# A change to a kernel

A Trainium2 kernel in Tile. Each change is traced through the code before it is run; then its result is given, and at the end why.

## The inputs

From the reference program:

~~~python
D_MODEL = 1024
BATCH = 1
SEQ = 512
DEPTH = 2
RET_WIDTH = D_MODEL // 2
RET_HEAD_DIM = 64
RET_HEADS = RET_WIDTH // RET_HEAD_DIM
DIFF_WIDTH = D_MODEL - RET_WIDTH
DIFF_HEAD_DIM = 64
DIFF_V_DIM = 2 * DIFF_HEAD_DIM
DIFF_HEADS = DIFF_WIDTH // DIFF_V_DIM
MIX_WIDTH = RET_WIDTH + DIFF_WIDTH
D_IN_PROJ = 4 * RET_WIDTH + 3 * DIFF_WIDTH
D_FF = -(-8 * D_MODEL // (3 * 256)) * 256
CHUNK = 128
Q_BLOCK = 128
EPS = 1e-6
CTX_LEN = 256
GRID_W = 64
N_MIXERS = 3
HEAD_DIM = 64
N_HEADS = D_MODEL // HEAD_DIM
N_KV_HEADS = max(1, N_HEADS // 4)
NA_WIN_H = 8
NA_WIN_W = 16
NA_QCOLS = 16
NA_KCOLS = NA_QCOLS + NA_WIN_W
SWA_RADIUS = 128
ROPE_THETA = 10000.0
D_FF_2 = ((8 * D_MODEL // 3 + 127) // 128) * 128
CONV_W = 3
RMS_EPS = 1e-6
NEG_INF = -1e30
N_LAYERS_NA = (DEPTH + N_MIXERS - 1) // N_MIXERS
N_LAYERS_SWA = (DEPTH + N_MIXERS - 2) // N_MIXERS
N_LAYERS_GA = (DEPTH + N_MIXERS - 3) // N_MIXERS
_drawn_inputs = setup_inputs
def setup_inputs(seed=0):
    out = dict(first_inputs(seed))
    for name, value in second_inputs(seed + 1).items():
        if name != "x":
            out[name + "_2"] = value
    return out
def setup_inputs(seed=0):
    import zlib
    import numpy as np
    out = dict(_drawn_inputs(seed))
    spreads = {}
    factors = {'ret_norm_g': 4.442,
     'dq_norm_g': 4.166,
     'dk_norm_g': 4.032,
     'lambda_q1': 2.861,
     'diff_norm_g': 3.921,
     'ffn_norm_g': 2.939,
     'ctx_2': 3.268,
     'b_mod_2': 3.475,
     'g_attn_2': 8.0,
     'g_ffn_2': 8.0,
     'na_g_q_2': 8.0,
     'na_g_k_2': 8.0,
     'na_rpb_2': 8.0,
     'swa_g_q_2': 8.0,
     'swa_g_k_2': 21.518,
     'swa_sink_2': 8.0,
     'ffn_conv_b_2': 8.0}
    for name, (base, spread) in spreads.items():
        noise = np.random.default_rng([zlib.crc32(name.encode()), seed]).standard_normal(out[name].shape)
        drawn = base * np.exp(spread * noise) if base else spread * noise
        out[name] = jnp.asarray(drawn.astype(out[name].dtype))
    for name, factor in factors.items():
        out[name] = (out[name] * factor).astype(out[name].dtype)
    return out
~~~

## The kernel

This version passes the check below. Parts that the changes do not touch are left out, as marked.

~~~python
import itertools
import math
from contextlib import ExitStack
import numpy as np
import concourse.bass as bass
import concourse.tile as tile
from concourse import mybir
from concourse.masks import make_identity
F32 = mybir.dt.float32
F32R = mybir.dt.float32r
AF = mybir.ActivationFunctionType
ALU = mybir.AluOpType
AX = mybir.AxisListType
PSUM = bass.MemoryType.PSUM
DRAM = bass.MemoryType.DRAM
P = 128
D = 1024
S = 512
NCTX = 256
NT = S // P
KD = D // P
DFF = 2816
NFF = DFF // P
NU = DFF // 256
EPS = 1e-6
BIG = 1e30
SW = 896
COLS = [("attn_norm_g", 16), ("ffn_norm_g", 16), ("g_attn", 16), ("g_ffn", 16), ("ret_g", 2), ("dq_g", 2),
        ("dk_g", 2), ("df_g", 2), ("na_gq", 1), ("na_gk", 1), ("c2", 16), ("conv_w", 2 * 3 * 44), ("conv_b", 2 * 44)]
ROWS = [("decay_f", 16), ("decay_b", 16), ("lam", 2 * 4 * 64), ("sink", 16), ("swa_gq", 64), ("swa_gk", 64)]
def offsets(parts):
    o, at = {}, 0
    for n, w in parts:
        o[n] = at
        at += w
    return o, at
CO, NCOL = offsets(COLS)
RO, NROW = offsets(ROWS)
TURNS = ("mm", "at", "mm", "at", "mm", "po")
NAS = (3, 3, 3, 3, 3, 3)
FS = (2, 1, 3, 2)
SWS = 0.75
A1P, BB, NMM, NAT, KB, NPT = 6, 6, 3, 2, 4, 3
GROUPS = [range(0, 2), range(2, 5), range(5, 8), range(8, 11)]
RAWB, WB, HB, DUPB, GRP = 3, 4, 7, 1, 3
PB, PTB, QQB, LA, NLA, LA1, LA2, NPB, QB = 8, 3, 8, 1, 1, 1, 2, 4, 4
class Act:
    def __init__(self):
        self.x, self.c = {}, {}
    def at(self, k, t0, n):
        t, o = (self.x, t0) if t0 < S else (self.c, t0 - S)
        h, l = t[k // 2]
        return h[:, k % 2, o:o + n], l[:, k % 2, o:o + n]
class Late:
    def __init__(self, n):
        self.n, self.q = n, []
    def __call__(self, f):
        self.q.append(f)
        if len(self.q) > self.n:
            self.q.pop(0)()
    def flush(self):
        while self.q:
            self.q.pop(0)()
class Fill:
    def __init__(self):
        self.q, self.credit, self.got = [], 0, {}
    def add(self, name, gen):
        self.q.append((name, gen))
    def one(self):
        w = next(self.q[0][1], None)
        if w is None:
            self.q.pop(0)
            return 0
        return w
    def step(self, n):
        self.credit += n
        while self.q and self.credit > 0:
            self.credit -= self.one()
    def need(self, name):
        while any(n == name for n, _ in self.q):
            self.one()
        return self.got.get(name)
class Kern:
    def __init__(self, tc, A, out, upto=None):
        self.tc, self.nc, self.A, self.out, self.upto = tc, tc.nc, A, out, upto
        self.n = 0
        self.back = iter(())
    def nm(self, s):
        self.n += 1
        return f"{s}_{self.n}"
    def t(self, pool, shape, tag, dt=F32, bufs=None):
        kw = {} if bufs is None else {"bufs": bufs}
        return pool.tile(shape, dt, tag=tag, name=self.nm(tag), **kw)
    def pool(self, es, name, bufs=2, side="left"):
        return es.enter_context(self.tc.tile_pool(name=self.nm(name), bufs=bufs, side=side, reuse_waits="tile"))
    def psum(self, es, name, bufs):
        return es.enter_context(self.tc.tile_pool(name=self.nm(name), bufs=bufs, space=PSUM, reuse_waits="tile"))
    def open_psum(self):
        self.pes = ExitStack()
        self.banks = {n: self.psum(self.pes, n, b) for n, b in (("mm", NMM), ("at", NAT), ("tp", 2), ("po", 1))}
        self.tpp = self.banks["tp"]
        self.turn = 0
    def bank(self, name):
        return self.t(self.banks[name], [P, 512], name)
    def alloc(self):
        self.turn += 1
        return self.bank(TURNS[self.turn % len(TURNS)])
    def col(self, name, i):
        o = CO[name] + i
        return self.cols[:, o:o + 1]
    def new_pairs(self, act, pairs, ctx):
        for p in pairs:
            act.x[p] = (self.t(self.H, [P, 2, S], "h", F32R), self.t(self.H, [P, 2, S], "l", F32R))
            if ctx:
                act.c[p] = (self.t(self.HC, [P, 2, NCTX], "hc", F32R), self.t(self.HC, [P, 2, NCTX], "lc", F32R))
    def load_w(self, parts, nk, n, pool=None, bufs=WB):
        nc = self.nc
        if isinstance(parts, tuple):
            return parts
        next(self.back, None)
        raw = self.t(self.wp, [P, 1024], "raw", bufs=RAWB)
        wh, wl = (self.t(pool or self.wp, [P, 1024], x, F32R, bufs=bufs) for x in ("wh", "wl"))
        rv = raw[:, :nk * n].rearrange("p (k n) -> p k n", k=nk)
        for p0, pn, c0, cn, src in parts:
            nc.sync.dma_start(rv[p0:p0 + pn, :, c0:c0 + cn], src)
        nc.scalar.copy(wh[:, :nk * n], raw[:, :nk * n])
# ... lines 127 to 129 left out
    def wparts(self, w, r0, nk, cols):
        parts, o = [], 0
        for c0, n in cols:
            parts.append((0, P, o, n, w[r0:r0 + nk * P, c0:c0 + n].rearrange("(k p) n -> p k n", p=P)))
            o += n
        return parts
    def wsrcs(self, w, cols, nk, ks=range(KD)):
        ks = list(ks)
        return [(ks[i:i + nk], self.wparts(w, ks[i] * P, nk, cols)) for i in range(0, len(ks), nk)]
    def early(self, srcs, n, pool=None, count=1):
        return [(ks, self.load_w(parts, len(ks), n, pool, count if pool else WB) if i < count else parts) for i, (ks, parts) in enumerate(srcs)]
    def mm3(self, ps, a, b, start, stop):
        mm = self.nc.tensor.matmul
        mm(ps, lhsT=a[0], rhs=b[0], start=start, stop=False)
        mm(ps, lhsT=a[0], rhs=b[1], start=False, stop=False)
        mm(ps, lhsT=a[1], rhs=b[0], start=False, stop=stop)
    def gemm_t(self, *a, **kw):
        for _ in self.gemm_t_steps(*a, **kw):
            pass
    def gemm_t_steps(self, act, srcs, n, groups, evac, alloc, pre=None):
        subs = [None] * len(srcs)
        nk = sum(len(ks) for ks, _ in srcs)
        for grp in groups:
            pss = [alloc() for _ in grp]
            cnt = 0
            for si, (ks, parts) in enumerate(srcs):
                if subs[si] is None:
                    subs[si] = self.load_w(parts, len(ks), n)
                    if pre and si == len(srcs) - 1:
                        pre()
                wh, wl = subs[si]
                for gi, i in enumerate(grp):
                    for kk, k in enumerate(ks):
                        self.mm3(pss[gi][:, :n], act.at(k, i * P, P), (wh[:, kk, :], wl[:, kk, :]), cnt + kk == 0, cnt + kk == nk - 1)
                    if si == len(srcs) - 1:
                        evac(i, pss[gi])
                    yield len(ks) * n / 1024
                cnt += len(ks)
    def gemm_f(self, *a, **kw):
        for _ in self.gemm_f_steps(*a, **kw):
            pass
    def gemm_f_steps(self, act, srcs, nf, ranges, evac, alloc, outer=False):
        subs = [None] * len(srcs)
        nk = sum(len(ks) for ks, _ in srcs)
        pss = {}
        for rs in ([[r] for r in ranges] if outer else [ranges]):
            for f in range(nf):
                for r in rs:
                    pss[f, r] = alloc()
            cnt = 0
            for si, (ks, parts) in enumerate(srcs):
                if subs[si] is None:
                    subs[si] = self.load_w(parts, len(ks), nf * P)
                wh, wl = subs[si]
                for f in range(nf):
                    for kk, k in enumerate(ks):
                        w = (wh[:, kk, f * P:(f + 1) * P], wl[:, kk, f * P:(f + 1) * P])
                        for r in rs:
                            self.mm3(pss[f, r][:, :r[1]], w, act.at(k, *r), cnt + kk == 0, cnt + kk == nk - 1)
                    if si == len(srcs) - 1 and rs[-1] == ranges[-1]:
                        evac(f, [(*r, pss[f, r]) for r in sorted(ranges)])
                    yield len(ks) * sum(r[1] for r in rs) / 1024
                cnt += len(ks)
    def pow_rstd(self, dst, v):
        self.nc.gpsimd.tensor_tensor(dst, v, self.mhalf[:, :v.shape[-1]], op=ALU.pow)
    def rstd(self, ss, width, pool):
        nc = self.nc
        v, r = self.t(pool, [P, 8], "rs_v", bufs=4), self.t(pool, [P, 8], "rs_r", bufs=4)
        n = ss.shape[-1]
        nc.vector.tensor_scalar(v[:, :n], ss, 1.0 / width, EPS, op0=ALU.mult, op1=ALU.add)
        self.pow_rstd(r[:, :n], v[:, :n])
        return r[:, :n]
    class Norm:
        def __init__(self, K, act, pool, tpp, nt, gain, shift=None):
            self.K, self.act, self.pool, self.tpp, self.nt, self.gain, self.shift = K, act, pool, tpp, nt, gain, shift
            self.ss = {}
            self.late = Late(NLA)
        def half(self, i, hf, xt):
            K, nc = self.K, self.K.nc
            if i not in self.ss:
                self.ss[i] = K.t(self.pool, [P, 2], "nss", bufs=6)
            jk = K.t(self.pool, [P, 512], "njk", bufs=1)
            nc.scalar.activation(jk, xt[:, 512 * hf:512 * hf + 512], AF.Square, accum_out=self.ss[i][:, hf:hf + 1])
            if hf == 1:
                self.tile(i, xt)
        def tile(self, i, xt):
# ... lines 216 to 224 left out
            self.nt -= 1
            if not self.nt:
                self.late.flush()
        def turn(self, i, xn):
# ... lines 229 to 231 left out
            for hb in range(2):
                ps = K.t(self.tpp, [P, 512], "tp")
                for k in range(4):
                    nc.tensor.transpose(ps[:, k * P:(k + 1) * P], xn[:, (4 * hb + k) * P:(4 * hb + k + 1) * P], K.ident)
                nv = K.t(pool, [P, 4, P], "nv", bufs=3)
                if s is not None and hb == 1:
                    for k in range(4):
                        nc.scalar.activation(nv[:, k, :], ps[:, k * P:(k + 1) * P], AF.Identity, bias=s[:, 4 + k:5 + k], scale=g[:, 4 + k:5 + k])
                else:
                    bc = lambda t: t[:, 4 * hb:4 * hb + 4].unsqueeze(2).to_broadcast([P, 4, P])
                    nc.vector.tensor_tensor(nv, ps.rearrange("p (k t) -> p k t", k=4), bc(g), op=ALU.mult)
                    if s is not None:
                        nc.vector.tensor_tensor(nv, nv, bc(s), op=ALU.add)
                for q in range(2):
# ... lines 246 to 249 left out
    def split(self, hl, v, engine):
        self.nc.scalar.copy(hl[0], v)
        engine.tensor_tensor(hl[1], v, hl[0].bitcast(F32), op=ALU.subtract)
    def split_gain(self, hl, ps, g):
        self.nc.scalar.mul(hl[0], ps, g)
        self.nc.vector.scalar_tensor_tensor(hl[1], ps, g, hl[0].bitcast(F32), op0=ALU.mult, op1=ALU.subtract)
    def head_rstd(self, q, nh, pool, dst):
        nc = self.nc
        sq = self.t(pool, [P, nh * 64], "junk", bufs=1)
        nc.scalar.activation(sq[:, :nh * 64], q, AF.Square)
        v = self.t(pool, [P, 8], "hss", bufs=4)
        nc.vector.tensor_reduce(v[:, :nh], sq[:, :nh * 64].rearrange("p (h d) -> p h d", d=64), axis=AX.X, op=ALU.add)
        nc.vector.tensor_scalar(v[:, :nh], v[:, :nh], 1.0 / 64, EPS, op0=ALU.mult, op1=ALU.add)
        self.pow_rstd(dst, v[:, :nh])
    def scale_heads(self, q, nh, r, engine):
        q3 = q.rearrange("p (h d) -> p h d", d=64)
        engine.tensor_tensor(q3, q3, r.unsqueeze(2).to_broadcast([P, nh, 64]), op=ALU.mult)
    def pair_scores(self, pss, q, k, qs, parts):
        mm = self.nc.tensor.matmul
        kh, kl = k
        for c0, cut in parts:
            for par, ps in enumerate(pss):
                e = slice(64 * par, 64 * par + 64)
                st, h, lo = q[par][:, qs], cut(kh[par]), cut(kl)[e]
                o = ps[:, c0:c0 + math.prod(h.shape[1:])]
                mm(o, lhsT=st, rhs=h, start=True, stop=False)
                mm(o, lhsT=st[e], rhs=lo, start=False, stop=True)
    def stack(self, q, c, ps, g):
        for par, t in enumerate(q):
            e, o = slice(64 * par, 64 * par + 64), slice(64 - 64 * par, 128 - 64 * par)
            ge = g if isinstance(g, float) else g[e]
            self.nc.scalar.mul(t[e, c], ps[e], ge)
            self.nc.vector.scalar_tensor_tensor(t[o, c], ps[e], ge, t[e, c].bitcast(F32), op0=ALU.mult, op1=ALU.subtract)
    def double(self, k, c, ps, g):
        kh, kl = k
        for par, t in enumerate(kh):
            e, o = slice(64 * par, 64 * par + 64), slice(64 - 64 * par, 128 - 64 * par)
            ge = g if isinstance(g, float) else g[e]
            self.nc.scalar.mul(t[e, c], ps[e], ge)
            self.nc.scalar.mul(t[o, c], ps[e], ge)
            self.nc.vector.scalar_tensor_tensor(kl[e, c], ps[e], ge, t[e, c].bitcast(F32), op0=ALU.mult, op1=ALU.subtract)
    def new_stack(self, pool, n, bufs):
        return [self.t(pool, [P, n], "qs", F32R, bufs=bufs) for _ in range(2)]
    def new_double(self, pool, n, bufs, lbufs):
        return [self.t(pool, [P, n], "kh", F32R, bufs=bufs) for _ in range(2)], self.t(pool, [P, n], "kl", F32R, bufs=lbufs)
    def turned(self, tpp, srcs):
        for i0 in range(0, len(srcs), 4):
            ps = self.t(tpp, [P, 512], "tp")
            m = min(4, len(srcs) - i0)
            self.transposes(ps, srcs[i0:i0 + m])
            yield slice(i0 * P, (i0 + m) * P), ps[:, :m * P]
    def transposes(self, ps, srcs):
        for i, s in enumerate(srcs):
            self.nc.tensor.transpose(ps[:, i * P:(i + 1) * P], s, self.ident)
    def setup(self, es):
        nc, tc, A = self.nc, self.tc, self.A
# ... lines 306 to 308 left out
        self.dp = es.enter_context(tc.tile_pool(name="dram", bufs=1, space=DRAM))
# ... lines 310 to 348 left out
        nc, A = self.nc, self.A
        ps = alloc()
# ... lines 351 to 369 left out
    def mod_gain(self, l, m, g, pool, n):
        gains, shifts = [], []
        for r in range(n):
            o = self.t(pool, [P, KD], "mg", bufs=4)
            self.nc.vector.scalar_tensor_tensor(o, self.modT[:, l, m + 1, :, r], 1.0, self.cols[:, CO[g] + 8 * l:CO[g] + 8 * l + 8],
                                                op0=ALU.add, op1=ALU.mult)
            gains.append(o)
            shifts.append(self.modT[:, l, m, :, r])
        return gains, shifts
    def gates(self, l, m, pool, n):
        out = []
        for r in range(n):
            t = self.t(pool, [P, D], "gt", bufs=n)
            self.nc.gpsimd.dma_start(t, self.modd[l, r, m * D:(m + 1) * D].partition_broadcast(P))
            out.append(t)
        return out
    def load_x(self, pool, src, nt, tag):
        x = []
        for i in range(nt):
            t = self.t(pool, [P, D], tag, bufs=nt)
            self.nc.sync.dma_start(t, src[i * P:(i + 1) * P, :])
            x.append(t)
        return x
    def adder(self, x, hook=None, gts=None, pool=None):
        nc = self.nc
        def add(i, hf, ps, last):
            xv = x[i][:, 512 * hf:512 * hf + 512]
            if gts is None:
                nc.vector.tensor_tensor(xv, ps, xv, op=ALU.add)
            else:
                t = self.t(pool, [P, 512], "ga", bufs=2)
                nc.vector.tensor_tensor(t, ps, gts[i // NT][:, 512 * hf:512 * hf + 512], op=ALU.mult)
                (nc.vector if last and hf else nc.gpsimd).tensor_tensor(xv, xv, t, op=ALU.add)
            if last and hook:
                hook(i, hf)
        return add
    def proj_out(self, w, mix, rows, pairs, add, order, grp, alloc, pre, then):
        for hf in range(2):
            srcs = [([2 * p, 2 * p + 1], rows(w, p, 512 * hf)) for p in pairs]
            groups = [order[i:i + grp] for i in range(0, len(order), grp)] if hf == 0 else [[i] for i in order]
            self.gemm_t(mix, srcs, 512, groups, lambda i, ps: add(i, hf, ps, True), alloc, then if hf else pre)
    def pair_rows(self, w, p, c0):
        return self.wparts(w, 2 * p * P, 2, [(c0, 512)])
    def grouped_rows(self, w, p, c0):
        pr, g = divmod(2 * p, 4)
        return [(64 * n, 64, 0, 512, w[(2 * pr + n) * 256 + g * 64:(2 * pr + n) * 256 + g * 64 + 128, c0:c0 + 512].rearrange("(k p) n -> p k n", p=64))
                for n in range(2)]
    def down(self, fa, wd, units, add, order, alloc, final, then=None):
        for hf in range(2):
            srcs = [([2 * u, 2 * u + 1], self.wparts(wd, 256 * u, 2, [(512 * hf, 512)])) for u in units]
            groups = [[i] for i in order] if final and hf else [order]
            self.gemm_t(fa, srcs, 512, groups, lambda i, ps: add(i, hf, ps, final), alloc, then if final and hf else None)
    def diff_cols(self, j):
        return [(2048 + 256 * j, 256), (2560 + 256 * j, 256)]
    def na_cols(self, pr):
        return [(P * pr, P), (1024 + P * pr, P), (2048 + P * pr, P)]
    def first_attn(self, l):
        if l < 2:
            return self.early(self.wsrcs(self.A["w_in"][l], self.diff_cols(0), 2), 512)
        if l == 2:
            return self.early(self.wsrcs(self.A["na_w_qkv"], self.na_cols(0), 2), 384)
        return self.early(self.wsrcs(self.A["swa_w_qkv"], [(1024, 512)], 2), 512)
    def attn1(self, l, act, first):
        nc, A = self.nc, self.A
# ... lines 434 to 436 left out
        tpp, alloc = self.tpp, self.alloc
# ... lines 438 to 441 left out
        ALL, TWO, ONE = [range(NT)], [[0, 1], [2, 3]], [[i] for i in range(NT)]
        fill = Fill()
        got = fill.got
        def tform(name, cols, post, groups=TWO, srcs=None):
            got[name] = tl = self.t(ap, [P, NT, 512], "tok", bufs=4)
            yield from self.gemm_t_steps(act, srcs or self.wsrcs(w, cols, 2), 512, groups, lambda i, ps: post(i, tl[:, i, :], ps), alloc)
        def plain(i, dst, ps):
            nc.scalar.copy(dst, ps)
        def silu(i, dst, ps):
            nc.scalar.activation(dst, ps, AF.Silu)
        def normed(i, dst, ps):
            nc.scalar.copy(dst, ps)
            rr = self.t(ap, [P, 8], "rr", bufs=2)
            self.head_rstd(dst, 8, ap, rr)
            self.scale_heads(dst, 8, rr, nc.vector)
        def diff_proj(j, groups=TWO, srcs=None):
            return tform(f"d{j}", self.diff_cols(j), normed, groups, srcs)
# ... lines 459 to 504 left out
        def diff_end(h, dah):
            ps = self.t(tpp, [P, 512], "tp")
            self.transposes(ps, [dah[:, i, :] for i in range(NT)])
            self.split_gain(mix.at(4 + h, 0, S), ps, self.sm[:, 2 + l:3 + l])
        def ret_proj(f):
            q, k = self.new_stack(ap, S, 4), self.new_double(ap, S, 4, 2)
            def ev(f, pl):
                if f == 0:
                    self.double(k, slice(0, S), pl[0][2], 1.0)
                else:
                    self.stack(q, slice(0, S), pl[0][2], 0.125)
            got[f"r{f}"] = q, k
            yield from self.gemm_f_steps(act, self.wsrcs(w, [(P * f, P), (512 + P * f, P)], 4), 2, [(0, 512)], ev, alloc)
# ... lines 518 to 541 left out
        def ret_values(f, i, st, ro, rv, rg):
            for par in range(2):
                nc.tensor.matmul(ro[64 * par:64 * par + 64, :], lhsT=rv[:, i, f * P + 64 * par:f * P + 64 * par + 64], rhs=st[par],
                                 start=i == 0, stop=i == NT - 1)
            if i == NT - 1:
                late(lambda: ret_end(f, ro, rg))
# ... lines 548 to 559 left out
        def ret_out(f, y):
            ps = self.t(tpp, [P, 512], "tp")
            self.transposes(ps, [y[:, i, :] for i in range(NT)])
            self.split_gain(mix.at(f, 0, S), ps, self.col("ret_g", l))
# ... lines 564 to 579 left out
    def ffn1(self, l, x, act, ap, add, first, mid, then):
        nc, A, tpp, alloc = self.nc, self.A, self.tpp, self.alloc
        wg, wu, wd = A["w_gate"][l], A["w_up"][l], A["w_down"][l]
        self.back = itertools.chain.from_iterable(self.mod_piece(l, m, ap, alloc, tpp) for m in range(6))
        for units in GROUPS:
# ... lines 585 to 590 left out
            for u in units:
                sg = {}
                def ev_g(f, pl):
                    sg[f] = self.t(ap, [P, 512], "sg", bufs=4)
                    for t0, n, ps in pl:
                        nc.scalar.activation(sg[f][:, t0:t0 + n], ps[:, :n], AF.Silu)
                def ev_u(f, pl):
                    nc.vector.tensor_tensor(sg[f], pl[0][2], sg[f], op=ALU.mult)
                    self.split(fa.at(2 * u + f, 0, S), sg[f], nc.gpsimd)
                self.gemm_f(act, self.wsrcs(wg, [(256 * u, 256)], 4) if u else first, 2, [(0, 512)] if u else [(0, 384), (384, 128)], ev_g, alloc, u == 0)
                self.new_pairs(fa, [u], False)
                self.gemm_f(act, self.wsrcs(wu, [(256 * u, 256)], 4), 2, [(0, 512)], ev_u, alloc)
            self.down(fa, wd, units, add, list(range(NT)), alloc, units[-1] == NU - 1, then)
    def run(self):
        nc, tc, A = self.nc, self.tc, self.A
        with ExitStack() as top:
            self.setup(top)
            self.open_psum()
            act = Act()
            tpp, alloc = self.tpp, self.alloc
            with ExitStack() as es:
                xp, npool, tpp = self.pool(es, "x0"), self.pool(es, "n"), self.tpp
                x = self.load_x(xp, A["x"], NT, "x")
                self.constants(npool)
                self.new_pairs(act, range(4), False)
                nm = self.Norm(self, act, npool, tpp, NT, [self.cols[:, CO["attn_norm_g"]:CO["attn_norm_g"] + 8]])
                for i in range(NT):
                    for hf in range(2):
                        nm.half(i, hf, x[i])
            first = None
            src = A["x"]
            hces = ExitStack()
            top.enter_context(hces)
            for l in range(2):
                xes = ExitStack()
                mix = self.attn1(l, act, first)
                xp, npool = self.pool(xes, "x"), self.pool(xes, "n")
                x, firsts = [], []
                act = Act()
                self.new_pairs(act, range(4), False)
                nm = self.Norm(self, act, npool, tpp, NT, [self.cols[:, CO["ffn_norm_g"] + 8 * l:CO["ffn_norm_g"] + 8 * l + 8]])
                self.proj_out(A["w_out"][l], mix, self.pair_rows, [2, 3, 0, 1], self.adder(x, lambda i, hf: nm.half(i, hf, x[i])),
                              list(range(NT)), NT, alloc, lambda: x.extend(self.load_x(xp, src, NT, "x")),
                              lambda: firsts.append(self.early(self.wsrcs(A["w_gate"][l], [(0, 256)], 4), 256, npool, 2)))
                with ExitStack() as fes:
                    ap = self.pool(fes, "f")
                    nxt = Act()
                    state = {}
                    def hook(i, hf):
                        if not state:
                            self.new_pairs(nxt, range(4), False)
                            if l == 0:
                                state["n"] = self.Norm(self, nxt, npool, tpp, NT, [self.cols[:, CO["attn_norm_g"] + 8:CO["attn_norm_g"] + 16]])
                            else:
                                state["n"] = self.Norm(self, nxt, npool, tpp, NT, *self.mod_gain(0, 0, "g_attn", npool, 1))
                        if hf == 1:
                            nc.sync.dma_start(self.xs[i * P:(i + 1) * P, :], x[i])
                        state["n"].half(i, hf, x[i])
                    if l == 1:
                        self.HC = self.pool(hces, "HC", HB, "right")
                    def context():
                        for p in range(4):
                            nxt.c[p] = (self.t(self.HC, [P, 2, NCTX], "hc", F32R), self.t(self.HC, [P, 2, NCTX], "lc", F32R))
                        cx = self.load_x(ap, A["ctx"], 2, "cx")
                        cn = self.Norm(self, nxt, npool, tpp, 2, *self.mod_gain(0, 0, "g_attn", npool, 2))
                        for i in range(2):
                            for hf in range(2):
                                cn.half(NT + i, hf, cx[i])
                    self.ffn1(l, x, act, ap, self.adder(x, hook), firsts.pop(), context if l == 1 else None,
                              lambda: firsts.append(self.first_attn(l + 1)))
                    first = firsts.pop()
                    act = nxt
                    src = self.xs
                    if l == 1 and self.upto == 1:
                        for i in range(NT):
                            nc.sync.dma_start(self.out[i * P:(i + 1) * P, :], x[i])
                xes.close()
            if self.upto == 1:
                self.pes.close()
                return
            self.block2(act, hces, first)
            self.pes.close()
    def normalise(self, ap, p, sm):
        nc = self.nc
        rec = self.t(ap, [P, 1], "rec", bufs=4)
        nc.vector.reciprocal(rec, sm)
        nc.vector.tensor_scalar(p, p, rec, None, op0=ALU.mult)
    def window(self, braw, off):
        return bass.AP(braw.tensor, braw.offset + off, [list(braw.ap[0]), [31, 8], [1, 32]])
    def na(self, act, first):
        nc, A = self.nc, self.A
        w = A["na_w_qkv"]
        aes = ExitStack()
        ap = self.pool(aes, "na", 2, "right")
        tpp, alloc = self.tpp, lambda: self.bank("mm")
        KCS, VAR = (0, 8, 24, 32), (0, 1, 1, 2)
        mix = Act()
        mask = self.t(ap, [P, 3, 32], "mask", bufs=1)
        nc.gpsimd.dma_start(mask, A["namask"])
        vd = self.t(self.dp, [8, S, P], "vd")
        groups = [(4,), (5,), (0,), (1,), (2,), (3,)]
        late = Late(LA2)
        fill = Fill()
        def unit(pr):
            qk = [self.t(ap, [P, 3, 384], "qk", bufs=3) for _ in range(2)]
            vb = self.t(ap, [P, 4, 2, P], "vb")
            fill.got[pr] = qk, vb
            def ev(i, ps):
                dst = qk[i // 3][:, i % 3, :]
                nc.scalar.copy(dst, ps[:, :384])
                if i < NT:
                    nc.sync.dma_start(vd[pr, i * P:(i + 1) * P, :], dst[:, 256:])
                rr = self.t(ap, [P, 4], "rr", bufs=2)
                self.head_rstd(dst[:, :256], 4, ap, rr)
                self.scale_heads(dst[:, :256], 4, rr, nc.vector)
            yield from self.gemm_t_steps(act, self.wsrcs(w, self.na_cols(pr), 2) if pr else first, 384, groups, ev, alloc)
            v4 = vd[pr].rearrange("(r c) f -> r c f", c=64)
            for c in range(4):
                for kt in range(2):
                    nc.sync.dma_start(vb[:, c, kt, :], v4[4 * kt:4 * kt + 4, KCS[c]:KCS[c] + 32, :])
        def prepare(pr, qk):
            q, k = self.new_stack(ap, 768, QB), self.new_double(ap, 768, KB, 1)
            ps = self.t(tpp, [P, 512], "tp")
            for i in range(NT):
                o = ps.rearrange("p (c r w) -> p r c w", c=4, w=16)[:, 2 * i:2 * i + 2]
                nc.tensor.transpose(o, qk[i // 3][:, i % 3, :P], self.ident)
            self.stack(q, slice(0, 512), ps, self.sm[:, 4:5])
            for c, ps in self.turned(tpp, [qk[i // 3][:, i % 3, P:256] for i in range(6)]):
                self.double(k, c, ps, self.col("na_gk", 0))
            for c, ps in self.turned(tpp, [qk[1][:, 1 + i, :P] for i in range(2)]):
                self.stack(q, slice(512, 768), ps, self.sm[:, 4:5])
            bias = []
            for par in range(2):
                braw = self.t(ap, [P, 265], "braw", bufs=1)
                nc.sync.dma_start(braw, A["rpb"][2 * pr + par])
                bb = []
                for v, off in enumerate((16, 8, 0)):
                    t = self.t(ap, [P, 8, 32], "bias", bufs=BB)
                    nc.gpsimd.tensor_tensor(t, mask[:, v, :].unsqueeze(1).to_broadcast([P, 8, 32]), self.window(braw, off), op=ALU.subtract)
                    bb.append(t)
                bias.append(bb)
            return q, k, bias
        def scores(c, q, k, bias):
            pss = [self.bank("at") for _ in range(2)]
            win = lambda t: t[:, :512].rearrange("p (r c) -> p r c", c=64)[:, :, KCS[c]:KCS[c] + 32]
            self.pair_scores(pss, q, k, slice(c * P, (c + 1) * P), [(256, lambda t: t[:, 512:]), (0, win)])
            return [softmax(ps, bias[par][VAR[c]]) for par, ps in enumerate(pss)]
        def softmax(ps, bias):
            mc, nm, sm = (self.t(ap, [P, 1], x, bufs=4) for x in ("mc", "nm", "sums"))
            nc.vector.tensor_reduce(mc, ps[:, 256:], axis=AX.X, op=ALU.min)
            nc.vector.tensor_tensor_reduce(out=ps[:, :256], in0=ps[:, :256], in1=bias.rearrange("p r w -> p (r w)"),
                                           scale=1.0, scalar=mc, op0=ALU.add, op1=ALU.min, accum_out=nm)
            p = self.t(ap, [P, 512], "p", bufs=NPB)
            nc.scalar.activation(p, ps, AF.Exp, scale=-1.0, bias=nm, accum_out=sm)
            self.normalise(ap, p, sm)
            return p
        def turned(srcs):
            (_, tp), = self.turned(tpp, srcs)
            pt = self.t(ap, [P, 512], "pt", bufs=NPT)
            nc.scalar.copy(pt, tp)
            return pt
        def values(pr, c, ps, po, qk, vb):
            pts = [turned([p[:, kt * P:(kt + 1) * P] for kt in range(4)]) for p in ps]
            pov = po.rearrange("p (r c w) -> p c r w", c=4, w=16)
            for kt in range(4):
                for par in range(2):
                    d = slice(64 * par, 64 * par + 64)
                    vs = vb[:, c, kt, d] if kt < 2 else qk[1][:, kt - 1, 256 + 64 * par:320 + 64 * par]
                    nc.tensor.matmul(pov[d, c], lhsT=vs, rhs=pts[par][:, kt * P:(kt + 1) * P], start=kt == 0, stop=kt == 3)
            if c == 3:
                split_out(pr, 0, S, po)
        def split_out(pr, t0, n, po):
            m = mix.at(pr, t0, n)
            nc.scalar.copy(m[0], po[:, :n])
            nc.vector.tensor_tensor(m[1], po[:, :n], m[0].bitcast(F32), op=ALU.subtract)
        def ctx_scores(q, k):
            pss = [self.bank("at") for _ in range(2)]
            for i in range(2):
                self.pair_scores(pss, q, k, slice(512 + i * P, 512 + (i + 1) * P), [(256 * i, lambda t: t[:, 512:])])
            return [ctx_softmax(ps) for ps in pss]
        def ctx_softmax(ps):
            nm, sm = (self.t(ap, [P, 2], x, bufs=2) for x in ("nm2", "sums2"))
            nc.vector.tensor_reduce(nm, ps.rearrange("p (i k) -> p i k", i=2), axis=AX.X, op=ALU.min)
            p = self.t(ap, [P, 512], "p", bufs=NPB)
            for i in range(2):
                nc.scalar.activation(p[:, 256 * i:256 * i + 256], ps[:, 256 * i:256 * i + 256], AF.Exp, scale=-1.0, bias=nm[:, i:i + 1], accum_out=sm[:, i:i + 1])
            rec = self.t(ap, [P, 2], "rec2")
            nc.vector.reciprocal(rec, sm)
            for i in range(2):
                nc.vector.tensor_scalar(p[:, 256 * i:256 * i + 256], p[:, 256 * i:256 * i + 256], rec[:, i:i + 1], None, op0=ALU.mult)
            return p
        def ctx_values(pr, ps, qk):
            pts = [turned([p[:, 256 * i + P * kt:256 * i + P * kt + P] for kt in range(2) for i in range(2)]) for p in ps]
            po = self.bank("po")
            for kt in range(2):
                for par in range(2):
                    nc.tensor.matmul(po[64 * par:64 * par + 64, :256], lhsT=qk[1][:, 1 + kt, 256 + 64 * par:320 + 64 * par],
                                     rhs=pts[par][:, 256 * kt:256 * kt + 256], start=kt == 0, stop=kt == 1)
            split_out(pr, S, NCTX, po)
        def pair(pr, qk, vb):
            q, k, bias = prepare(pr, qk)
# ... lines 792 to 796 left out
            late(lambda ps=ps: ctx_values(pr, ps, qk))
            po = []
            for c in range(4):
                ps = scores(c, q, k, bias)
                def then(c=c, ps=ps):
                    if not po:
                        po.append(self.bank("po"))
                    values(pr, c, ps, po[0], qk, vb)
                late(then)
                fill.step(NAS[2 + c])
        for pr in range(8):
            fill.add(pr, unit(pr))
        for pr in range(8):
            pair(pr, *fill.need(pr))
        late.flush()
        aes.close()
        return mix
    def conv(self, l, F, pl, pool, W):
        nc = self.nc
        t = self.t(pool, [P, W], "cu", bufs=4)
        cw = lambda tap: self.col("conv_w", (3 * l + tap) * 44 + F)
        stt = lambda o, a, tap: nc.vector.scalar_tensor_tensor(o, a, cw(tap), o, op0=ALU.mult, op1=ALU.add)
        for t0, n, ps in pl:
            nc.scalar.activation(t[:, t0:t0 + n], ps[:, :n], AF.Identity, bias=self.col("conv_b", 44 * l + F), scale=cw(1))
        for j, (t0, n, ps) in enumerate(pl):
            stt(t[:, t0 + 1:t0 + n], ps[:, :n - 1], 0)
            stt(t[:, t0:t0 + n - 1], ps[:, 1:n], 2)
            if j and t0 != S:
                m0, m, before = pl[j - 1]
                stt(t[:, t0:t0 + 1], before[:, m - 1:m], 0)
                stt(t[:, t0 - 1:t0], ps[:, 0:1], 2)
        return t
    def ffn2(self, l, x, act, nt, ap, alloc, add, order, first, mid, then):
        nc, A = self.nc, self.A
        wu, wd = A["ffn_w_up"][l], A["ffn_w_down"][l]
        W = nt * P
        whole = [(0, 512), (512, 256)][:1 + (nt > NT)]
        start = [(512, 256), (0, 512)] if nt > NT else [(0, 384), (384, 128)]
        for units in GROUPS:
            fa = Act()
            for u in units:
                av = {}
                def ev_a(f, pl):
                    av[f] = self.conv(l, 2 * u + f, pl, ap, W)
                def ev_g(f, pl):
                    g = self.conv(l, NFF + 2 * u + f, pl, ap, W)
                    nc.scalar.activation(g, g, AF.Silu)
                    nc.vector.tensor_tensor(g, av[f], g, op=ALU.mult)
                    for t0, n in whole:
                        self.split(fa.at(2 * u + f, t0, n), g[:, t0:t0 + n], nc.gpsimd)
                self.gemm_f(act, self.wsrcs(wu, [(256 * u, 256)], 4) if u else first, 2, whole if u else start, ev_a, alloc, u == 0)
                if u == 0:
                    mid()
                self.new_pairs(fa, [u], nt > NT)
                self.gemm_f(act, self.wsrcs(wu, [(DFF + 256 * u, 256)], 4), 2, whole, ev_g, alloc)
            self.down(fa, wd, units, add, order, alloc, units[-1] == NU - 1, then)
    def swa(self, act, qp, hces, first):
        nc, A = self.nc, self.A
        w = A["swa_w_qkv"]
        kv = self.t(qp, [P, 6, 512], "kv", bufs=1)
        rk = self.t(qp, [P, 6, 4], "rk", bufs=1)
        tab = self.t(qp, [P, 2, 2, NT, 64], "tab", bufs=1)
        rope = self.t(qp, [P, NT, 2, 32], "rt1", bufs=1)
        nc.gpsimd.dma_start(rope, A["rope"])
        cos, sin = rope[:, :, 0, :], rope[:, :, 1, :]
        for j, name in enumerate(("swa_gq", "swa_gk")):
            g1 = self.rows[:, RO[name]:RO[name] + 32].unsqueeze(1).to_broadcast([P, NT, 32])
            g2 = self.rows[:, RO[name] + 32:RO[name] + 64].unsqueeze(1).to_broadcast([P, NT, 32])
            nc.gpsimd.tensor_tensor(tab[:, j, 0, :, 0:32], cos, g1, op=ALU.mult)
            nc.gpsimd.tensor_tensor(tab[:, j, 0, :, 32:64], cos, g2, op=ALU.mult)
            nc.gpsimd.tensor_tensor(tab[:, j, 1, :, 0:32], sin, g2, op=ALU.mult)
            nc.vector.tensor_scalar(tab[:, j, 1, :, 0:32], tab[:, j, 1, :, 0:32], -1.0, None, op0=ALU.mult)
            nc.gpsimd.tensor_tensor(tab[:, j, 1, :, 32:64], sin, g1, op=ALU.mult)
        def rope_apply(v, nh, j, i):
            t1, t2 = (self.t(qp, [P, 8, 64], x, bufs=1)[:, :nh, :] for x in ("rt1", "rt2"))
            bc = lambda t: t.unsqueeze(1).to_broadcast([P, nh, t.shape[-1]])
            nc.vector.tensor_tensor(t1, v, bc(tab[:, j, 0, i, :]), op=ALU.mult)
            nc.gpsimd.tensor_tensor(t2[:, :, 0:32], v[:, :, 32:64], bc(tab[:, j, 1, i, 0:32]), op=ALU.mult)
            nc.gpsimd.tensor_tensor(t2[:, :, 32:64], v[:, :, 0:32], bc(tab[:, j, 1, i, 32:64]), op=ALU.mult)
            nc.vector.tensor_tensor(v, t1, t2, op=ALU.add)
        def ev_kv(i, ps):
            nc.scalar.copy(kv[:, i, :], ps)
            self.head_rstd(kv[:, i, :256], 4, qp, rk[:, i, :])
            k3 = kv[:, i, :256].rearrange("p (h d) -> p h d", d=64)
            if i < NT:
                rope_apply(k3, 4, 1, i)
            else:
                nc.vector.tensor_tensor(k3, k3, self.rows[:, RO["swa_gk"]:RO["swa_gk"] + 64].unsqueeze(1).to_broadcast([P, 4, 64]), op=ALU.mult)
            self.scale_heads(kv[:, i, :256], 4, rk[:, i, :], nc.vector)
        def q_unit(pr, gh):
            q = self.t(qp, [P, NT, 256], "q", bufs=2)
            fill.got[pr, gh] = q
            def ev(i, ps):
                v = q[:, i, :]
                for n in range(2):
                    nc.scalar.copy(v.rearrange("p (g n d) -> p n g d", g=2, n=2)[:, n], ps[:, P * n:P * n + P].rearrange("p (g d) -> p g d", g=2))
                rq = self.t(qp, [P, 4], "rq", bufs=2)
                self.head_rstd(v, 4, qp, rq)
                rope_apply(v.rearrange("p (h d) -> p h d", d=64), 4, 0, i)
                self.scale_heads(v, 4, rq, nc.vector)
            yield from self.gemm_t_steps(act, self.wsrcs(w, [(512 * pr + 256 * n + P * gh, P) for n in range(2)], 4), 256, [[i] for i in range(NT)], ev, lambda: alloc())
        self.gemm_t(act, first, 512, [[i] for i in (4, 5, 0, 1, 2, 3)], ev_kv, self.alloc)
        hces.close()
        mix = Act()
        aes = ExitStack()
        ap = self.pool(aes, "sw", 2, "right")
        mask = self.t(ap, [P, 768], "mask", bufs=1)
        nc.gpsimd.dma_start(mask, A["swmask"])
        def scores(pr, gh, j, k, q, runs, m0):
            ln = sum(P * len(r) for r in runs)
            sums, nm, es_, rec = (self.t(ap, [P, 4], x, bufs=4) for x in ("sums", "nm", "es", "rec"))
            ns = self.nsink[:, 8 * pr:8 * pr + 8].rearrange("p (n h g) -> p h g n", n=2, h=2)[:, gh]
            pb = []
            for g in range(2):
                pss = [self.t(scp, [P, 1024], "sc") for _ in range(2)]
                parts, o = [], 0
                for r in runs:
                    parts.append((o, lambda t, r=r: t[:, r[0] * P:r[-1] * P + P]))
                    o += P * len(r)
                self.pair_scores(pss, q[g], k, slice(j * P, (j + 1) * P), parts)
                for n, ps in enumerate(pss):
                    x = 2 * g + n
                    p = self.t(ap, [P, 640], "p", bufs=PB)
                    nc.vector.tensor_tensor_reduce(out=p[:, :ln], in0=ps[:, :ln], in1=mask[:, m0:m0 + ln], scale=1.0,
                                                   scalar=ns[:, g, n:n + 1], op0=ALU.add, op1=ALU.min, accum_out=nm[:, x:x + 1])
                    nc.scalar.activation(p[:, :ln], p[:, :ln], AF.Exp, scale=-1.0, bias=nm[:, x:x + 1], accum_out=sums[:, x:x + 1])
                    pb.append(p)
            nc.vector.tensor_tensor(es_.rearrange("p (g n) -> p g n", g=2), nm.rearrange("p (g n) -> p g n", g=2), ns, op=ALU.subtract)
            nc.scalar.activation(es_, es_, AF.Exp)
            nc.vector.tensor_tensor(es_, es_, sums, op=ALU.add)
            nc.vector.reciprocal(rec, es_)
            for x in range(4):
                nc.vector.tensor_scalar(pb[x][:, :ln], pb[x][:, :ln], rec[:, x:x + 1], None, op0=ALU.mult)
            return pb
        def values(pr, gh, j, pb, kts):
            po = self.t(tpp, [P, 512], "tp")
            for b, kt in enumerate(kts):
                tp = self.t(tpp, [P, 512], "tp")
                self.transposes(tp, [pb[2 * g + n][:, b * P:(b + 1) * P] for n in range(2) for g in range(2)])
                pt = self.t(ap, [P, 512], "pt", bufs=PTB)
                if b == 1:
                    nc.vector.tensor_copy(pt, tp)
                else:
                    nc.scalar.copy(pt, tp)
                for n in range(2):
                    c0 = 256 + 64 * (2 * pr + n)
                    nc.tensor.matmul(po[64 * n:64 * n + 64, :256], lhsT=kv[:, kt, c0:c0 + 64], rhs=pt[:, 256 * n:256 * n + 256],
                                     start=b == 0, stop=b == len(kts) - 1)
            h, lo = (t[:, :, j * P:(j + 1) * P] for t in mix.x[2 * pr + gh])
            po = po[:, :256].rearrange("p (g q) -> p g q", g=2)
            nc.scalar.copy(h, po)
            nc.vector.tensor_tensor(lo, po, h.bitcast(F32), op=ALU.subtract)
        late = Late(LA)
        turns = [(pr, gh) for pr in range(2) for gh in range(2)]
        fill = Fill()
        for t in turns:
            fill.add(t, q_unit(*t))
        alloc = self.alloc
        fill.need(turns[0])
        self.pes.close()
        es = ExitStack()
        scp, tpp = self.psum(es, "sc", 2), self.psum(es, "tp", 4)
        alloc = lambda: self.t(tpp, [P, 512], "tp")
        for pr, gh in turns:
            qt = fill.need((pr, gh))
            if gh == 0:
                k = self.new_double(ap, 768, 2, 1)
                for c, ps in self.turned(tpp, [kv[:, i, P * pr:P * pr + P] for i in range(6)]):
                    self.double(k, c, ps, 1.0)
            q = []
            for g in range(2):
                q.append(self.new_stack(ap, S, QQB))
                for c, ps in self.turned(tpp, [qt[:, i, P * g:P * g + P] for i in range(NT)]):
                    self.stack(q[g], c, ps, -0.125)
            self.new_pairs(mix, [2 * pr + gh], False)
            for j in range(NT):
                if j == NT - 1:
                    runs, m0 = [[j - 1, j], [4, 5]], 0
                else:
                    runs, m0 = [[4, 5], [j, j + 1]] + ([[j - 1]] if j else []), P
                pb = scores(pr, gh, j, k, q, runs, m0)
                late(lambda pr=pr, gh=gh, j=j, pb=pb, kts=[kt for r in runs for kt in r]: values(pr, gh, j, pb, kts))
                fill.step(SWS)
        late.flush()
        es.close()
        self.open_psum()
        aes.close()
        return mix
    def layer2(self, l, act, hces, first):
        nc, A = self.nc, self.A
        nt = 6 if l == 0 else NT
        order = [4, 5, 0, 1, 2, 3][6 - nt:]
        xes, qes = ExitStack(), ExitStack()
        if l == 0:
            mix = self.na(act, first)
            w, rows = A["na_w_o"], self.pair_rows
        else:
            mix = self.swa(act, self.pool(qes, "q", 2), hces, first)
            w, rows = A["swa_w_o"], self.grouped_rows
        qes.close()
        tpp, alloc = self.tpp, self.alloc
        xp, npool = self.pool(xes, "x"), self.pool(xes, "n")
        x, firsts = [], []
        act = Act()
        self.new_pairs(act, range(4), nt > NT)
        gains = self.mod_gain(l, 3, "g_ffn", npool, 1 + (nt > NT))
        nm = self.Norm(self, act, npool, tpp, nt, *gains)
        with ExitStack() as ges:
            gp = self.pool(ges, "g")
            gts = self.gates(l, 2, gp, 1 + (nt > NT))
            def load():
                x.extend(self.load_x(xp, self.xs, NT, "x"))
                if nt > NT:
                    x.extend(self.load_x(xp, A["ctx"], 2, "cx"))
            self.proj_out(w, mix, rows, range(4), self.adder(x, lambda i, hf: nm.half(i, hf, x[i]), gts, gp), order, 2 if l == 0 else 1, alloc, load,
                          lambda: firsts.append(self.early(self.wsrcs(A["ffn_w_up"][l], [(0, 256)], 4), 256, npool, 1 + l)))
        nxt = Act()
        state = {}
        def hook(i, hf):
            if l == 1:
                nc.sync.dma_start(self.out[i * P:(i + 1) * P, 512 * hf:512 * hf + 512], x[i][:, 512 * hf:512 * hf + 512])
                return
            if not state:
                self.new_pairs(nxt, range(4), True)
                state["n"] = self.Norm(self, nxt, npool, tpp, nt, *self.mod_gain(1, 0, "g_attn", npool, 2))
            if hf == 1 and i < NT:
                nc.sync.dma_start(self.xs[i * P:(i + 1) * P, :], x[i])
            state["n"].half(i, hf, x[i])
        with ExitStack() as fes:
            ap = self.pool(fes, "f")
            gts = []
            self.ffn2(l, x, act, nt, ap, alloc, self.adder(x, hook, gts, ap), order, firsts.pop(),
                      lambda: gts.extend(self.gates(l, 5, ap, 1 + (nt > NT))),
                      lambda: l or firsts.append(self.first_attn(3)))
        xes.close()
        return nxt, firsts.pop() if firsts else None
    def block2(self, act, hces, first):
        act, first = self.layer2(0, act, hces, first)
        self.layer2(1, act, hces, first)
def colvec(v):
    return np.ascontiguousarray(v.reshape(-1, 128).T)
# ... lines 1038 to 1093 left out
def build(nc, A, out, upto=None):
    with tile.TileContext(nc) as tc:
        Kern(tc, A, out, upto).run()
def kernel(**inputs):
    import concourse.bacc as _bacc
    from concourse.bass_utils import run_bass_kernel_spmd as _run
    nc = _bacc.Bacc("TRN2", target_bir_lowering=False, num_devices=1)
    arrays, args = {}, {}
    for n, a in host(inputs).items():
        arrays[f"in_{n}_dram"] = a
        args[n] = nc.dram_tensor(f"in_{n}_dram", a.shape, F32, kind="ExternalInput").ap()
    out = nc.dram_tensor("out_0_dram", (S, D), F32, kind="ExternalOutput").ap()
    build(nc, args, out)
    r = _run(nc, [arrays], core_ids=[0])
    return r.results[0]["out_0_dram"].reshape(1, S, D)
~~~

## The check

Each version is built for the chip and then run in the instruction-level simulator with its race detector on. The run must end, and the outputs must be finite and agree with the reference within bounds. A version can fail by a data race, a semaphore race, a deadlock, NaN or inf, wrong values, a read of memory that it has not written, or a refusal by the build. The simulator fills memory that was never written with NaN and refuses most reads of bytes that still belong to an earlier tile. Tile gives a tile its slot at its first write; tiles of one tag take their slots in the order in which the code first writes them, while other ready work may be reordered; a deadlock over slots is found when the kernel is built.

## Change 1, to the kernel above

~~~diff
--- before.py
+++ after.py
@@ -37,6 +37,7 @@
 CO, NCOL = offsets(COLS)
 RO, NROW = offsets(ROWS)
 TURNS = ("mm", "at", "mm", "at", "mm", "po")
+SWX = "mm"
 NAS = (3, 3, 3, 3, 3, 3)
 FS = (2, 1, 3, 2)
 SWS = 0.75
@@ -851,7 +852,7 @@
                 self.gemm_f(act, self.wsrcs(wu, [(DFF + 256 * u, 256)], 4), 2, whole, ev_g, alloc)
             self.down(fa, wd, units, add, order, alloc, units[-1] == NU - 1, then)
     def swa(self, act, qp, hces, first):
-        nc, A = self.nc, self.A
+        nc, A, tpp = self.nc, self.A, self.tpp
         w = A["swa_w_qkv"]
         kv = self.t(qp, [P, 6, 512], "kv", bufs=1)
         rk = self.t(qp, [P, 6, 4], "rk", bufs=1)
@@ -894,7 +895,7 @@
                 self.head_rstd(v, 4, qp, rq)
                 rope_apply(v.rearrange("p (h d) -> p h d", d=64), 4, 0, i)
                 self.scale_heads(v, 4, rq, nc.vector)
-            yield from self.gemm_t_steps(act, self.wsrcs(w, [(512 * pr + 256 * n + P * gh, P) for n in range(2)], 4), 256, [[i] for i in range(NT)], ev, lambda: alloc())
+            yield from self.gemm_t_steps(act, self.wsrcs(w, [(512 * pr + 256 * n + P * gh, P) for n in range(2)], 4), 256, [[i] for i in range(NT)], ev, lambda: self.bank("mm"))
         self.gemm_t(act, first, 512, [[i] for i in (4, 5, 0, 1, 2, 3)], ev_kv, self.alloc)
         hces.close()
         mix = Act()
@@ -906,19 +907,25 @@
             ln = sum(P * len(r) for r in runs)
             sums, nm, es_, rec = (self.t(ap, [P, 4], x, bufs=4) for x in ("sums", "nm", "es", "rec"))
             ns = self.nsink[:, 8 * pr:8 * pr + 8].rearrange("p (n h g) -> p h g n", n=2, h=2)[:, gh]
+            more = self.bank(SWX) if ln > 512 else None
+            cut = lambda r: lambda t: t[:, r[0] * P:r[-1] * P + P]
             pb = []
             for g in range(2):
-                pss = [self.t(scp, [P, 1024], "sc") for _ in range(2)]
-                parts, o = [], 0
-                for r in runs:
-                    parts.append((o, lambda t, r=r: t[:, r[0] * P:r[-1] * P + P]))
-                    o += P * len(r)
-                self.pair_scores(pss, q[g], k, slice(j * P, (j + 1) * P), parts)
+                pss = [self.bank("at") for _ in range(2)]
+                self.pair_scores(pss, q[g], k, slice(j * P, (j + 1) * P), [(256 * i, cut(r)) for i, r in enumerate(runs[:2])])
+                if more is not None:
+                    mss = [more[:, (2 * g + n) * P:(2 * g + n + 1) * P] for n in range(2)]
+                    self.pair_scores(mss, q[g], k, slice(j * P, (j + 1) * P), [(0, cut(runs[2]))])
                 for n, ps in enumerate(pss):
                     x = 2 * g + n
                     p = self.t(ap, [P, 640], "p", bufs=PB)
-                    nc.vector.tensor_tensor_reduce(out=p[:, :ln], in0=ps[:, :ln], in1=mask[:, m0:m0 + ln], scale=1.0,
-                                                   scalar=ns[:, g, n:n + 1], op0=ALU.add, op1=ALU.min, accum_out=nm[:, x:x + 1])
+                    lead = ns[:, g, n:n + 1]
+                    if more is not None:
+                        nc.vector.tensor_tensor_reduce(out=p[:, 512:], in0=mss[n], in1=mask[:, m0 + 512:m0 + 640], scale=1.0,
+                                                       scalar=lead, op0=ALU.add, op1=ALU.min, accum_out=nm[:, x:x + 1])
+                        lead = nm[:, x:x + 1]
+                    nc.vector.tensor_tensor_reduce(out=p[:, :512], in0=ps, in1=mask[:, m0:m0 + 512], scale=1.0,
+                                                   scalar=lead, op0=ALU.add, op1=ALU.min, accum_out=nm[:, x:x + 1])
                     nc.scalar.activation(p[:, :ln], p[:, :ln], AF.Exp, scale=-1.0, bias=nm[:, x:x + 1], accum_out=sums[:, x:x + 1])
                     pb.append(p)
             nc.vector.tensor_tensor(es_.rearrange("p (g n) -> p g n", g=2), nm.rearrange("p (g n) -> p g n", g=2), ns, op=ALU.subtract)
@@ -929,7 +936,7 @@
                 nc.vector.tensor_scalar(pb[x][:, :ln], pb[x][:, :ln], rec[:, x:x + 1], None, op0=ALU.mult)
             return pb
         def values(pr, gh, j, pb, kts):
-            po = self.t(tpp, [P, 512], "tp")
+            po = self.bank("po")
             for b, kt in enumerate(kts):
                 tp = self.t(tpp, [P, 512], "tp")
                 self.transposes(tp, [pb[2 * g + n][:, b * P:(b + 1) * P] for n in range(2) for g in range(2)])
@@ -951,12 +958,7 @@
         fill = Fill()
         for t in turns:
             fill.add(t, q_unit(*t))
-        alloc = self.alloc
         fill.need(turns[0])
-        self.pes.close()
-        es = ExitStack()
-        scp, tpp = self.psum(es, "sc", 2), self.psum(es, "tp", 4)
-        alloc = lambda: self.t(tpp, [P, 512], "tp")
         for pr, gh in turns:
             qt = fill.need((pr, gh))
             if gh == 0:
@@ -978,8 +980,6 @@
                 late(lambda pr=pr, gh=gh, j=j, pb=pb, kts=[kt for r in runs for kt in r]: values(pr, gh, j, pb, kts))
                 fill.step(SWS)
         late.flush()
-        es.close()
-        self.open_psum()
         aes.close()
         return mix
     def layer2(self, l, act, hces, first):
~~~

### Trace

1. Hunks in order.
- `SWX = "mm"`: new constant naming a PSUM pool.
- `swa` binds `tpp = self.tpp` (tag "tp", 2 banks; formerly a private pool of 4).
- `q_unit` allocates from "mm" (NMM = 3) instead of `alloc()`.
- `scores`: two "at" banks (NAT = 2) of [P, 512] replace the "sc" tiles of [P, 1024]; the third run goes to `more` from "mm"; the reduction is split in two, and the second takes `nm[:, x:x+1]` as scalar.
- `values`: `po` comes from "po" (1 bank).
- The closing of `self.pes`, the "sc"/"tp" pools and the reopening `open_psum()` are removed.

2. Left out in part: `setup`, `constants`, `host` and the tail of `load_w`; the contents of `swmask` and `nsink` are not printed and are unchanged by the diff.

3. PSUM space. `open_psum` holds 3 + 2 + 2 + 1 = 8 banks and stays open until `self.pes.close()` in `run`. No new pool opens. `self.turn` is no longer reset, which only shifts the rotation in `alloc`; after `swa`, `proj_out` uses groups of 1 and `down` groups of 4, and any four consecutive entries of TURNS hold at most 2 "mm", 2 "at", 1 "po". These fit. With the pool boundaries go their waits; each bank is now reused under the per-tile waits of its tag.

4. Shapes per j. j = 0: runs [[4,5],[0,1]], ln 512, m0 128, no `more`. j = 1: [[4,5],[1,2],[0]], ln 640. j = 2: [[4,5],[2,3],[1]], ln 640. j = 3: [[2,3],[4,5]], ln 512, m0 0. `runs[:2]` are always 256 wide, so offsets 0 and 256 equal the old ones and fill the bank. The mask slices `128:640` and `640:768` end at the tile's 768 columns. `cut(r)` binds r at the call. `p[:, 512:]` is 128 wide, as is `mss[n]`; `values` reads block 4 of `p` for the fifth key tile, the same order as before.

5. The split minimum. First reduce: initial value `ns[:, g, n]`, result in `nm[:, x]`. Second: scalar `nm[:, x]`, written by the instruction before on VectorE, result to the same column. The Trainium skill, "VectorE: DVE Perf Modes", warns that such a same-engine read needs a semaphore; both instructions name `nm` as operands, so Tile draws the read-after-write edge. The scalar is read as the seed and the accumulator is written at the end, so the result is the minimum of the seed and all 640 entries. Each reduce has one PSUM tensor input and one SBUF input from partition 0, a legal pairing.

6. Written-bits in `more`. Each quarter gets `start=True` then `start=False, stop=True` back to back. In `pair_scores` the order is par 0 (two matmuls, columns 0:128 for g = 0), then par 1 (columns 128:256). The second `start=True` clears the bits of the whole bank only after the first group has finished, and clears bits, not data. For g = 1 the same holds on 256:384 and 384:512. No two groups are open together, so the sums are right. The VectorE reads of g = 0 and the matmuls of g = 1 are two engines on one tile, which Tile serialises.

7. Row tiles in one bank. The lines are
`mm(o, lhsT=st, rhs=h, start=True, stop=False)` with 128 rows and
`mm(o, lhsT=st[e], rhs=lo, start=False, stop=True)` with `e = slice(64 * par, 64 * par + 64)`, 64 rows starting at partition 0 for par 0 and at 64 for par 1.
In the old code `pss[0]` and `pss[1]` were separate tiles, so a bank received only one of the two 64-row tiles. The new "at" pair keeps that. `mss[0]` and `mss[1]` are both slices of `more`: one bank now takes, for g = 0, A (rows 0:128, columns 0:128), B (rows 0:64, columns 0:128), C (rows 0:128, columns 128:256), D (rows 64:128, columns 128:256), all on 128 output partitions. Can B and D write the bank at the same time? The Trainium skill, "PSUM — Partial Sum Buffer", states that different row tiles may not access one bank at once, that software must synchronise them, and that two such writes into one bank and quadrant raise the collision error. Tile gives two TensorE instructions queue order only, and no semaphore stands between B and D. What separates them is C, a full-array matmul. The Trainium skill, "TensorE: Matmul & The Clock Gate", states that matmuls start and end in program order and that those in distinct row groups run concurrently; it does not state that an intervening full-array matmul waits for the earlier one to finish its PSUM writes. So no printed line orders B before D. Between g = 0 and g = 1 the VectorE reads give a wait, but the pair B', D' repeats inside g = 1. The first occurrence is pr 0, gh 0, j = 1.

8. Slots of "mm". `q_unit` yields 4·256/1024 = 1 per source, two yields per tile: the first after the first half of the contraction (bank open), the second after evacuation. With credit 0.75 per step: step 1 takes one yield (credit −0.25, bank open), step 2 one (−0.5, closed), step 3 one (−0.75, open), step 4 none. At most one bank is open across a `scores` call, and `more` takes a second, whose readers all lie within that call. Three slots suffice, and no reader of a held slot is written after a later allocation that needs it.

9. Slots of "at", "po", "tp". The two "at" banks of g = 0 are read by the reduces before g = 1 allocates; those reduces need `p` slots: PB = 8, four for j−1 pending under `Late(1)` and four for j, as before. `values` writes and evacuates `po` within one call, and the K/V projection's possible "po" tile is evacuated by `ev_kv` earlier. Each `tp` is copied to `pt` straight after its transposes, so two banks rotate without a cycle. In `po`, the groups n = 0, 1 sit on partitions 0:64 and 64:128, different quadrants, with 128-row operands.

10. Weighing. Space, shapes, slots, written-bits and the chained minimum close. The open point is step 7: two different 64-row tiles now write the single bank `more` with only queue order and one full-array matmul between them. Should C count as ordering them, the version passes; no printed line establishes that. The forecast is a PSUM bank conflict at the first `pair_scores(mss, ...)`, reported as a data race.

Verdict before the run: it fails with a data race (chance of passing: 42 in 100).

### Result

The version failed with a data race.

~~~text
PsumBankConflict: PSUM bank conflict (core 0): PE WRITE(mm_4191_21198) and the earlier PE WRITE(mm_4191_21198) both use PSUM bank 2, partitions 0-31, and nothing orders them: the earlier instruction is PE instruction #12052 and engine PE is only synchronized with PE instructions through #12050. PSUM collision: two Tensor Engine matmuls from different row tiles (stationary operands at SBUF partitions 0 and 64, tiling mode 64x128) write the same PSUM bank quadrant (partitions 0-127 and 0-127) without ordering. The PE array runs different row tiles of one tiling mode concurrently; on trn2 this is NRT error 1004 (PSUM_COLLISION) at 4 or more fp32 columns per matmul and silently wrong sums at 1-2 columns.
Prior Instruction I-21210 :  PE Matmult out=[dt.float32@mm_4191_21198_set:[[512, 128], [1, 128]]] in=[dt.float32r@kl_4159_21084_set:[[768, 64], [1, 128]], dt.float32r@qs_4162_21105_set+128:[[512, 64], [1, 128]]] start_tensor_calc=False stop_tensor_calc=True tile_size=(64, 128) tile_position=(0, 0) 
Current Instruction I-21212 :  PE Matmult out=[dt.float32@mm_4191_21198_set+128:[[512, 128], [1, 128]]] in=[dt.float32r@kl_4159_21084_set+49152:[[768, 64], [1, 128]], dt.float32r@qs_4163_21106_set+32896:[[512, 64], [1, 128]]] start_tensor_calc=False stop_tensor_calc=True tile_size=(64, 128) tile_position=(64, 0) 
~~~

## Trying a fix

Step 7 found it: I-21210 is its B (position (0, 0), columns from 0), I-21212 its D (position (64, 0), offset +128 in mm_4191_21198). PE #12052 is B, synchronised only through #12050. The repair must give each `par` its own bank, as the "at" pair has.

~~~diff
--- before.py
+++ after.py
@@ -908,5 +908,5 @@
             sums, nm, es_, rec = (self.t(ap, [P, 4], x, bufs=4) for x in ("sums", "nm", "es", "rec"))
             ns = self.nsink[:, 8 * pr:8 * pr + 8].rearrange("p (n h g) -> p h g n", n=2, h=2)[:, gh]
-            more = self.bank(SWX) if ln > 512 else None
+            more = [self.bank(SWX) for _ in range(2)] if ln > 512 else None
             cut = lambda r: lambda t: t[:, r[0] * P:r[-1] * P + P]
             pb = []
@@ -915,5 +915,5 @@
                 self.pair_scores(pss, q[g], k, slice(j * P, (j + 1) * P), [(256 * i, cut(r)) for i, r in enumerate(runs[:2])])
                 if more is not None:
-                    mss = [more[:, (2 * g + n) * P:(2 * g + n + 1) * P] for n in range(2)]
+                    mss = [m[:, g * P:(g + 1) * P] for m in more]
                     self.pair_scores(mss, q[g], k, slice(j * P, (j + 1) * P), [(0, cut(runs[2]))])
                 for n, ps in enumerate(pss):
~~~

Each third-run bank now sees only one 64-row tile, for both values of g, and reuse follows the VectorE reads. Space stays at 8 banks. The new risk is slots: two "mm" banks plus at most one open `q_unit` bank make exactly NMM = 3, with all readers of the pair inside `scores`. The chained reduce that shares `nm` as scalar and accumulator had not been reached safely, so a hidden second fault remains possible but unlikely. Chance of passing: 88 in 100.

The patched version passed the check.

The run confirms that with separate banks for the parities the two writes no longer conflict and need no ordering, and that three "mm" slots suffice without a deadlock. Separate banks are not the only possible repair, as the try puts it: a wait between the two writes would also meet the rule. It is a simulator run; the patched version was not run on a chip. The patch cures the fault and keeps the whole change. It gives up a spare "mm" bank: at j = 1 the pair and the open `q_unit` bank hold all three. Both hunks are needed together.

## Why change 1 failed

The rule comes from the message and from the PSUM page cited in step 7: different row tiles may not write one bank at once, and software must order them; disjoint columns do not help. Before the change each parity had its own "sc" tile, so the same `pair_scores` lines never put both 64-row positions into one bank. On a chip, overlapping writes of 128 columns raise error 1004 by that page; whether the matmul between prevents the overlap is not run.

The trace in hindsight. The forecast was right, and for the real cause. Step 7 decided it; the query offset +128 agrees with j = 1, and column 0 with g = 0, the first occurrence it names. The result settles the doubt of step 10 for the checker: the full-array matmul C does not count as ordering. Steps 5, 8 and 9 are supported by the patched version, which keeps the chained minimum and the "at", "po" and "tp" slots and takes two "mm" banks, one more than step 8 counted.

To carry over. When a change packs matmul outputs that had separate PSUM tiles into slices of one bank, check the start partition and row count of each matmul's operands: partial-row matmuls at different row positions must not write one bank and quadrant at the same time. In one tiling mode they need separate banks or quadrants, or a wait or an explicit drain between them, since neither queue order nor disjoint columns keeps them apart.
